# A change to a kernel

A Trainium2 kernel in raw Bass for eight cores. Each change is traced through the code before it is run; then its result is given, and at the end why.

## The inputs

From the reference program:

~~~python
D_MODEL = 1024
BATCH = 4
SEQ = 4096
DEPTH = 1
MEM_LEN = 256
HEAD_DIM = 64
N_ATTN_HEADS = 8
ATTN_WIDTH = N_ATTN_HEADS * HEAD_DIM
CONV_WIDTH = D_MODEL - ATTN_WIDTH
MIX_WIDTH = ATTN_WIDTH + CONV_WIDTH
IN_PROJ_COLS = 3 * ATTN_WIDTH + 3 * CONV_WIDTH
DILATED_PATTERNS = ((128, 1), (512, 4), (2048, 16))
SEQ_PAD_MULT = max(w for w, _ in DILATED_PATTERNS)
N_BUCKETS = 32
BUCKET_MAX_EXACT = N_BUCKETS // 2
BUCKET_MAX_DISTANCE = 2048
SHORT_CONV_K = 3
FFN_CONV_K = 3
D_FF = 2816
N_MEM_HEADS = 4
MEM_HEAD_DIM = D_MODEL // N_MEM_HEADS
EPS = 1e-6
def setup_inputs(seed: int = 0) -> dict:
    key = jax.random.key(seed)
    ks = iter(jax.random.split(key, 32))
    f32 = jnp.float32
    L = DEPTH
    def dense(shape, fan_in):
        return jax.random.normal(next(ks), shape, f32) * fan_in ** -0.5
    def gain(shape):
        return 1.0 + 0.02 * jax.random.normal(next(ks), shape, f32)
    return {
        "x": jax.random.normal(next(ks), (BATCH, SEQ, D_MODEL), f32),
        "mem": jax.random.normal(next(ks), (BATCH, MEM_LEN, D_MODEL), f32),
        "rel_bias": 0.2 * jax.random.normal(next(ks), (N_ATTN_HEADS, N_BUCKETS), f32),
        "g_mix": gain((L, D_MODEL)),
        "w_in": dense((L, D_MODEL, IN_PROJ_COLS), D_MODEL),
        "w_short_conv": dense((L, SHORT_CONV_K, CONV_WIDTH), SHORT_CONV_K),
        "g_attn_out": gain((L, ATTN_WIDTH)),
        "g_conv_out": gain((L, CONV_WIDTH)),
        "w_out": dense((L, MIX_WIDTH, D_MODEL), MIX_WIDTH),
        "g_xattn": gain((L, D_MODEL)),
        "g_mem": gain((L, D_MODEL)),
        "w_xq": dense((L, D_MODEL, D_MODEL), D_MODEL),
        "w_xk": dense((L, D_MODEL, D_MODEL), D_MODEL),
        "w_xv": dense((L, D_MODEL, D_MODEL), D_MODEL),
        "w_xo": dense((L, D_MODEL, D_MODEL), D_MODEL),
        "g_ffn": gain((L, D_MODEL)),
        "w_up": dense((L, D_MODEL, 2 * D_FF), D_MODEL),
        "w_ffn_conv": dense((L, FFN_CONV_K, 2 * D_FF), FFN_CONV_K),
        "b_ffn_conv": 0.02 * jax.random.normal(next(ks), (L, 2 * D_FF), f32),
        "w_down": dense((L, D_FF, D_MODEL), D_FF),
        "g_final": gain((D_MODEL,)),
    }
~~~

## The kernel

This version passes the check below. Parts that the changes do not touch are left out, as marked.

~~~python
import math
from contextlib import ExitStack
import numpy as np
import concourse.bass as bass
import concourse.mybir as mybir
from concourse.bass_utils import run_bass_kernel_spmd
F32, BF16 = mybir.dt.float32, mybir.dt.bfloat16
AF = mybir.ActivationFunctionType
ALU = mybir.AluOpType
P = 128
# ... lines 11 to 17 stand in the diff
NPAIR, NSLOT = 22, 3
DOWN_ORDER = (3, 4, 5, 6, 7, 0, 1, 2)
EPS = 1e-6
NV = 240
C_GMIX, C_GX, C_GMEM, C_GFFN, C_GFIN, C_GATT, C_GCONV, C_WSC, C_WFC, C_BFC, C_FLAG, C_EPS, C_TINY = \
    0, 8, 16, 24, 32, 40, 44, 48, 60, 192, 236, 237, 238
SB0 = 16512
def cols(start, step, count):
    return slice(start, start + step * (count - 1) + 1, step)
# ... lines 27 to 29 left out
        self.past = {}
    def wait_ge(self, sem, v):
        if v > self.past.get(sem.name, 0):
            self.e.wait_ge(sem, v)
            self.past[sem.name] = v
def build_program():
    nc = bass.Bass("TRN2", target_bir_lowering=False)
    def din(name, shape):
        return nc.dram_tensor(name, shape, F32, kind="ExternalInput").ap()
    xT = din("xT", [1024, 4096]).rearrange("(c p) t -> p c t", p=128)
# ... lines 40 to 46 left out
    w_out_d = din_w("w_out", [1024, 1024])
    w_xq_d = din_w("w_xq", [1024, 1024])
    w_xk_d = din_w("w_xk", [1024, 1024])
    w_xv_d = din_w("w_xv", [1024, 1024])
    w_xo_d = din_w("w_xo", [1024, 1024])
# ... lines 52 to 58 stand in the diff
    def sb(name, off, ncols, dt=F32):
        return nc.alloc_sbuf_tensor_at(name, [128, ncols], dt, offset=SB0 + off).ap()
    def v3(ap, a):
# ... lines 62 to 147 stand in the diff
    s_og, s_oadd = sem("oproj_pe"), sem("oadd_dve")
    s_xsq, s_xst, s_xln, s_xrs, s_hq = sem("xsq_act"), sem("xstat_pe"), sem("xln_act"), sem("xrstd_act"), sem("hq_dve")
    s_qg, s_qea, s_qed = sem("xq_pe"), sem("xqevac_act"), sem("xqevac_dve")
    s_sc, s_xe, s_dn, s_dln, s_drd = sem("xscore_pe"), sem("xexp_act"), sem("xden_pe"), sem("xdenln_act"), sem("xdenrec_act")
    s_xav, s_ox, s_xg, s_xadd = sem("xav_pe"), sem("ox_dve"), sem("xo_pe"), sem("xadd_dve")
    s_fsq, s_fst, s_fln, s_frs, s_hf = sem("fsq_act"), sem("fstat_pe"), sem("fln_act"), sem("frstd_act"), sem("hf_dve")
    s_hf0 = sem("hf0_dve")
    s_up, s_t0, s_tp1, s_tp2, s_si, s_ab = (sem("up_pe"), sem("tap0_act"), sem("tap1_dve"), sem("tap2_dve"),
# ... lines 156 to 165 stand in the diff
        kind, i, t0, n = BL[j]
        first = t0 if kind == "c" else (2048 if i == 0 else t0)
        return list(range(first // 128, (t0 + n) // 128))
    def order_of(j):
# ... lines 170 to 193 stand in the diff
    for j, order in enumerate(orders):
        for what, k in order:
# ... lines 196 to 199 left out
            elif what in ("V", "K", "Q", "B", "C", "X", "M"):
# ... lines 201 to 203 left out
                if what in ("V", "K", "Q", "M"):
                    on = "dve" if what == "K" and BL[j][0] == "c" else "act"
# ... lines 206 to 226 stand in the diff
    for hp in range(4):
        n_grp = 0
# ... lines 229 to 245 left out
        batches.append(dict(hp=hp, kind="x", no=0, di=0, units=[u], first=True, last=True))
# ... lines 247 to 250 left out
    N_BT, N_GR = len(batches), n_grp
    hp_end = [max(i for i, b_ in enumerate(batches) if b_["hp"] == hp) + 1 for hp in range(4)]
    hp_grp = [batches[hp_end[hp] - 1]["grp"] + 1 for hp in range(4)]
    up_items = [(q, b_) for b_ in range(NFB) for q in (0, 1)]
    up_items += [(q, b_) for q in range(2, NPAIR - 3) for b_ in range(NFB)]
    up_items += [(q, b_) for b_ in range(NFB) for q in range(NPAIR - 3, NPAIR)]
# ... lines 257 to 262 stand in the diff
        lo_, hi_ = 5632 * pos, 5632 * (pos + 1)
        need = [up_no[q, NFB - 1] + 1 for q in range(NPAIR - 3, NPAIR) if lo_ < 4096 * (q % NSLOT + 1) and 4096 * (q % NSLOT) < hi_]
# ... lines 265 to 277 left out
        for oc in range(8):
# ... lines 279 to 281 left out
        for oc in range(8):
# ... lines 283 to 294 left out
        for oc in range(8):
# ... lines 296 to 302 left out
    for m, (j, oc) in enumerate(down_items):
        bank_no["down", j, oc] = m % 6
        bank_no["zst", j] = 6 + j % 2
    def ps(key, n, c0=0):
# ... lines 307 to 309 left out
    def _(t):
# ... lines 311 to 316 left out
        def run(out, pairs):
            for i, (lhsT, rhs) in enumerate(pairs):
                m = t.matmul(out, lhsT=lhsT, rhs=rhs, start=i == 0, stop=i == len(pairs) - 1)
            return m
# ... lines 321 to 371 left out
        def qk(n):
# ... lines 373 to 377 left out
            for ui, us in enumerate(bt["units"]):
                for u in us:
                    k0 = u["r"] + u["d"] * u["m0"]
# ... lines 381 to 397 stand in the diff
            if bt["first"]:
# ... lines 399 to 423 stand in the diff
                for h in range(2):
                    free[b0 + h] = (s_acc, bt["grp"] + 1)
# ... lines 426 to 439 left out
        ostat(0)
        for j, (e0, n) in enumerate(EB):
            if j + 1 < NEB:
                ostat(j + 1)
            pe.wait_ge(s_mx, 2 * j + 2)
# ... lines 445 to 451 stand in the diff
            pe.wait_ge(s_xsq, j + 1)
            b = bank_no["xst", j]
# ... lines 454 to 456 left out
        for j, (e0, n) in enumerate(EB):
# ... lines 458 to 475 left out
            for hd in range(4):
# ... lines 477 to 483 left out
                for dc in range(2):
                    b = take(bank_no["xav", j, hd, dc])
                    c0 = (2 * hd + dc) * 128
# ... lines 487 to 490 left out
            for oc in range(8):
                b = take(bank_no["xo", j, oc])
# ... lines 493 to 499 stand in the diff
            free[b] = (s_fln, j + 1)
        fstat(0)
# ... lines 502 to 521 left out
        for m, (j, oc) in enumerate(down_items):
# ... lines 523 to 536 left out
    def _(a):
        act = Eng(a)
        def rstd(key, n, dim, ln, rs, ln_sem, ln_val, rs_sem):
            a.activation(out=ln[:, 0:n], in_=ps(key, n), func=AF.Ln, scale=1.0 / dim, bias=vcol(C_EPS)).then_inc(ln_sem, 1)
            act.wait_ge(ln_sem, ln_val)
            return a.activation(out=rs[:, 0:n], in_=ln[:, 0:n], func=AF.Exp, scale=-0.5).then_inc(rs_sem, 1)
        def sq_of(k):
            m = norm_no[k]
            act.wait_ge(s_st1, m - 1)
            if k == "m":
                act.wait_ge(d_mem, 16)
# ... lines 548 to 555 stand in the diff
            act.wait_ge(s_st1, m)
            act.wait_ge(s_h1, m - 1)
            rstd(("st", k), 256 if k == "m" else BL[k][3], 1024.0, rstd1, rstd1, s_ln1, m, s_rs1)
        def evac(j, what, k):
            kind, i, t0, n = BL[j]
# ... lines 561 to 569 stand in the diff
                out, src_ = vm3[:, :, (k - 4) * 256:(k - 3) * 256], v3(src(512), 2)
            elif what == "K":
                c0 = max(t0, 2048 if kind == "o" else 0)
# ... lines 573 to 579 stand in the diff
            x = tab[:, 1536 * hp:1536 * (hp + 1)]
            a.activation(out=x, in_=x, func=AF.Exp).then_inc(s_T, 1)
        sq_of(0)
        ln_of(0)
        for j in range(NB):
            n = BL[j][3]
            for what, k in orders[j]:
# ... lines 587 to 590 left out
                elif what == "C":
# ... lines 592 to 594 left out
                    a.activation(out=c_sb[:, 0:n], in_=ps((j, what, k), n), func=AF.Copy).then_inc(s_c1, 1)
                    if j == NB - 1:
                        table(k)
                elif what in ("V", "K", "Q", "M") and ev_no[j, what, k][0] == "act":
                    evac(j, what, k)
# ... lines 600 to 611 stand in the diff
                act.wait_ge(s_qk, n + 1)
                if n >= 4:
                    act.wait_ge(s_av, n - 3)
                if n == 0:
                    act.wait_ge(s_pg1, N_PG)
                b0 = 2 * (n % 2)
# ... lines 618 to 626 left out
        def onorm(j):
            e0, n = EB[j]
            for half, src in enumerate((attnT3, convT3)):
# ... lines 630 to 635 left out
                act.wait_ge(s_ors, m)
                rstd(("ost", j, half), n, 512.0, lnb2, (rsa, rsc)[half], s_oln, m + 1, s_ors)
# ... lines 638 to 647 stand in the diff
            rstd(("xst", j), n, 1024.0, lnb2, rsx, s_xln, j + 1, s_xrs)
        act.wait_ge(s_ost, 2 * NEB)
# ... lines 650 to 652 left out
        for j, (e0, n) in enumerate(EB):
# ... lines 654 to 669 left out
            for hd in range(4):
# ... lines 671 to 675 left out
                a.activation(out=lnx[:, 0:n], in_=ps(("dn", j, hd), n), func=AF.Ln).then_inc(s_dln, 1)
                act.wait_ge(s_dln, m + 1)
# ... lines 678 to 691 stand in the diff
        def silu(i):
            n = fblk[up_items[i][1]][1]
            act.wait_ge(s_tp2, 2 * i + 1)
            a.activation(out=tg[i % 2][:, 0:n], in_=tg[i % 2][:, 0:n], func=AF.Silu).then_inc(s_si, 1)
# ... lines 696 to 708 left out
        for m, (j, oc) in enumerate(down_items):
            f0, n = fblk[j]
            act.wait_ge(s_dadd, m + 1)
            if m == 0:
# ... lines 713 to 724 stand in the diff
        def scaled(out3, src3, nch, gain, rs):
            for c in range(nch):
                i = v.scalar_tensor_tensor(out=out3[:, c, :], in0=src3[:, c, :], scalar=vcol(gain + c), in1=rs,
                                           op0=ALU.mult, op1=ALU.mult)
            return i
# ... lines 730 to 735 stand in the diff
            if k == "m":
                dve.wait_ge(d_mem, 16)
                scaled(memn3, ms3, 8, C_GMEM, rstd1[:, 0:256]).then_inc(s_h1, 1)
                dve.wait_ge(s_h1, m)
                for i in range(4):
# ... lines 741 to 750 stand in the diff
            u, wc = ub[:, oc, :], C_WSC + oc * 3
# ... lines 752 to 771 left out
        for j in range(NB):
            kind, i, t0, n = BL[j]
            for what, k in orders[j]:
                if what == "h":
                    h_of(k)
                elif what == "K" and ev_no[j, what, k][0] == "dve":
                    dve.wait_ge(s_pg1, pg_no[j, what, k])
# ... lines 779 to 785 stand in the diff
            dve.wait_ge(s_av, batches.index(bt) + 1)
            b0 = 4 + 2 * (gr % 2)
            src = v3(psall[:, b0 * 512:b0 * 512 + 1024], 2)
            if bt["hp"] >= 2:
                dve.wait_ge(s_attn, 2 * (bt["hp"] - 1))
# ... lines 791 to 814 stand in the diff
            dve.wait_ge(s_e, n + 1)
            if bt["kind"] == "x":
                dve.wait_ge(s_T, 5)
                v.tensor_tensor(out=p_[:, 0:20], in0=p_[:, 0:20], in1=xtab[:, 20 * bt["hp"]:20 * bt["hp"] + 20],
                                op=ALU.mult).then_inc(s_p, 1)
# ... lines 820 to 847 left out
        for j, (e0, n) in enumerate(EB):
            if j + 1 < NEB:
                onorm(j + 1)
# ... lines 851 to 857 stand in the diff
            dve.wait_ge(s_xrs, j + 1)
# ... lines 859 to 865 stand in the diff
                dve.wait_ge(s_sc, 8 * j)
            for oc in range(1, 8, 2):
                dve.wait_ge(s_qg, 8 * j + oc + 1)
                v.tensor_copy(out=qx3[:, oc, 0:n], in_=ps(("xq", j, oc), n)).then_inc(s_qed, 1)
# ... lines 870 to 872 left out
            for hd in range(4):
                m = 4 * j + hd
                for dc in range(2):
                    dve.wait_ge(s_drd, m + 1)
                    dve.wait_ge(s_xav, 2 * m + dc + 1)
                    v.tensor_tensor(out=hq3[j % 2][:, 2 * hd + dc, 0:n], in0=ps(("xav", j, hd, dc), n), in1=rdx[:, 0:n],
# ... lines 879 to 895 stand in the diff
        fnorm(0)
        for i, (q, j) in enumerate(up_items):
# ... lines 898 to 904 left out
            for half, fc, tt in ((0, q, tg[i % 2]), (1, 22 + q, tv[i % 2])):
                dve.wait_ge(s_tp1, 2 * i + half + 1)
                v.scalar_tensor_tensor(out=tt[:, 0:n], in0=ps(("up", q, j, half), n, 2), scalar=vcol(C_WFC + fc * 3 + 2),
                                       in1=tt[:, 0:n], op0=ALU.mult, op1=ALU.add).then_inc(s_tp2, 1)
        def znorm(j):
            f0, n = fblk[j]
# ... lines 911 to 923 stand in the diff
        znorm(NFB - 1)
    @block.gpsimd
    def _(g):
        pool = Eng(g)
        def load_w(k):
            c0 = 512 * W_COL[k]
# ... lines 930 to 936 stand in the diff
        for no, j, k in m_no:
            if k > 0:
# ... lines 939 to 951 stand in the diff
        def load_pair(q):
            g.dma_start(out=wup3[q % NSLOT], in_=w_up_d[:, q, :].rearrange("p (a b) -> p a b", a=16)).then_inc(d_wup[q % NSLOT], 16)
        def load_down(oc):
            g.dma_start(out=wdn3[oc], in_=w_down_d[:, oc, :].rearrange("p (a b) -> p a b", a=NPAIR)).then_inc(d_wdn[oc], 16)
# ... lines 956 to 970 left out
    def _(sy):
# ... lines 972 to 1016 stand in the diff
def _t5_bucket_np(dist):
# ... lines 1018 to 1042 left out
    x, mem = f(x), f(mem)
    rel_bias = f(rel_bias)
    vecs = np.zeros((128, NV), np.float32)
# ... lines 1046 to 1075 left out
        m.update(xT=xTl, memT=np.ascontiguousarray(mem[b].T), vecs=v)
# ... lines 1077 to 1089 left out
~~~

## The check

Each version is built for the chip and then run in the instruction-level simulator with its race detector on. The run must end, and the outputs must be finite and agree with the reference within bounds. A version can fail by a data race, a semaphore race, a deadlock, NaN or inf, wrong values, a read of memory that it has not written, or a refusal by the build. The simulator fills memory that was never written with NaN and refuses most reads of bytes that still belong to an earlier tile. The race detector takes semaphore waits and drains, with what follows from them, as order. Queue order serves between TensorE's matmuls and transposes, except in the row-tile case below; on another engine it does not order a compute instruction's write after an earlier compute instruction's read, whatever the distance. It also counts as data races, when nothing orders them, two engines on one PSUM bank and 32-partition quadrant, reads included; two matmuls from different row tiles of one tiling mode into one bank and quadrant; and two Pool instructions in which different Q7 cores both read or both write the same 16 partitions, the cores being counted from each operand's start partition. A wait on an engine's compute instruction covers its earlier compute instructions. Most reads of SBUF or PSUM bytes last written under another tensor's name are refused, padding included.

## Change 1, to the kernel above

~~~diff
--- before.py
+++ after.py
@@ -11,7 +11,7 @@
 E0, NE = 2046, 2050
 EB = [(0, 412), (412, 410), (822, 410), (1232, 410), (1642, 408)]
 NEB, EBW = 5, 412
-CTX = [(512 * i, 512) for i in range(4)]
+CTX = [(0, 256), (256, 512), (768, 512), (1280, 512), (1792, 256)]
 OWN = [(2036, 396), (2432, 384), (2816, 512), (3328, 384), (3712, 384)]
 MAXN = 512
 FBW, NFB = 410, 5
@@ -52,7 +52,7 @@
     w_up_d = din("w_up", [22 * 128, 2048]).rearrange("(a p) n -> p a n", p=128)
     w_down_d = din("w_down", [8 * 128, 2816]).rearrange("(a p) n -> p a n", p=128)
     yT = nc.dram_tensor("yT", [1024, 2048], F32, kind="ExternalOutput").ap().rearrange("(c p) t -> p c t", p=128)
-    vscr = nc.dram_tensor("vscr", [4096, 512], BF16, kind="Internal").ap()
+    vscr = nc.dram_tensor("vscr", [4, 4096, 192], BF16, kind="Internal").ap()
     stack = ExitStack()
     def sem(name):
         return stack.enter_context(nc.semaphore(name))
@@ -62,86 +62,86 @@
         return ap.rearrange("p (a b) -> p a b", a=a)
     vecs = sb("vecs", 0, NV)
     ones = sb("ones", 960, 128, BF16)
-    kT3 = v3(sb("kT", 1216, 4 * 4096, BF16), 4)
-    convT3 = v3(sb("convT", 33984, 4 * NE, BF16), 4)
-    qT_all = sb("qT", 50400, 4 * NE, BF16)
-    qT = [qT_all[:, NE * (3 - hp):NE * (4 - hp)] for hp in range(4)]
-    V1 = v3(sb("V1", 66816, 18 * 512, BF16), 144)
+    kT3 = v3(sb("kT", 1344, 4 * 4096, BF16), 4)
+    convT3 = v3(sb("convT", 34112, 4 * NE, BF16), 4)
+    qT3 = v3(sb("qT", 50528, 4 * NE, BF16), 4)
     kmT3 = v3(sb("kmT", 204640, 8 * 256, BF16), 8)
     vm3 = v3(sb("vm", 208736, 2 * 1024, BF16), 2)
     G_V, G_K, G_Q, G_B, G_C, G_X = 0, 1, 2, 3, 4, 5
     W_COL = {G_V: 2, G_K: 1, G_Q: 0, G_B: 3, G_C: 4, G_X: 5}
-    w_in3 = [v3(sb(f"w_in{g}", 85504 + 8192 * g, 8 * 512, BF16), 8) for g in range(6)]
-    xs = sb("xs", 134656, 8 * MAXN)
-    sq1 = sb("sq1", 151040, 8 * MAXN, BF16)
-    hN = [sb(f"hN{i}", (167680, 159232)[i], 8 * MAXN, BF16) for i in range(2)]
-    vst = [sb(f"vst{i}", 175872 + 1024 * i, 512, BF16) for i in range(3)]
-    c_sb = sb("c_sb", 178944, MAXN)
-    ub = v3(sb("ub", 180992, 4 * 516), 4)
-    ms3 = v3(sb("mstage", 180992, 8 * 256), 8)
-    t1 = sb("t1", 189248, MAXN)
-    rstd1 = sb("rstd1", 191296, MAXN)
-    wm3 = v3(sb("wm", 193344, 8 * 256, BF16), 8)
-    memn3 = v3(sb("memn", 197440, 8 * 256, BF16), 8)
-    V4 = v3(sb("V4", 85504, 22 * 512, BF16), 176)
-    V16 = v3(sb("V16", 134656, 32 * 512, BF16), 256)
-    tab = sb("tab", 192288, 24 * 256, BF16)
-    xtab = sb("xtab", 132928, 80, BF16)
-    e_sb = [sb(f"e_sb{i}", 167680 + 2048 * i, 1024, BF16) for i in range(4)]
-    acc3 = [v3(sb(f"acc{i}", (108288, 175872)[i], 2 * NE), 2) for i in range(2)]
-    flags = sb("flags", 133120, 64, BF16)
+    w_in3 = [v3(sb(f"w_in{g}", 66944 + 8192 * g, 8 * 512, BF16), 8) for g in range(6)]
+    xs = [sb(f"xs{i}", 116096 + 16384 * i, 8 * MAXN) for i in range(2)]
+    sq1 = sb("sq1", 148864, 8 * MAXN, BF16)
+    hN = [sb(f"hN{i}", 157056 + 8192 * i, 8 * MAXN, BF16) for i in range(2)]
+    NVST = {"c": 2, "o": 3}
+    vst = {"c": [sb(f"vstc{i}", 173440 + 1536 * i, 768, BF16) for i in range(2)],
+           "o": [sb(f"vsto{i}", 176512 + 1536 * i, 768, BF16) for i in range(3)]}
+    c_sb = sb("c_sb", 181120, MAXN)
+    ub = v3(sb("ub", 183168, 4 * 516), 4)
+    ms3 = v3(sb("mstage", 183168, 8 * 256), 8)
+    t1 = sb("t1", 191424, MAXN)
+    rstd1 = sb("rstd1", 193472, MAXN)
+    wm3 = v3(sb("wm", 195520, 8 * 256, BF16), 8)
+    memn3 = v3(sb("memn", 199616, 8 * 256, BF16), 8)
+    Vt3 = [v3(sb(f"V{i}", (116096, 66944)[i], 72 * 192, BF16), 72) for i in range(2)]
+    tab = sb("tab", 148864, 24 * 256, BF16)
+    xtab = sb("xtab", 198080, 80, BF16)
+    e_sb = [sb(f"e_sb{i}", 165248 + 2048 * i, 1024, BF16) for i in range(4)]
+    acc3 = [v3(sb(f"acc{i}", (173440, 94592)[i], 2 * NE), 2) for i in range(2)]
+    rec = sb("rec", 189856, NE)
     attnT3 = kT3[:, :, 0:NE]
-    xall3 = v3(sb("xres", 59072, 8 * NE), 8)
-    w_out3 = v3(sb("w_out_sb", 134656, 8 * 1024, BF16), 8)
-    w_xq3 = v3(sb("w_xq_sb", 151040, 8 * 1024, BF16), 8)
-    w_xo3 = v3(sb("w_xo_sb", 167680, 8 * 1024, BF16), 8)
-    mixed3 = [v3(sb(f"mixed{i}", 184064 + 6592 * i, 8 * EBW, BF16), 8) for i in range(2)]
-    hq3 = [v3(sb(f"hq{i}", 184064 + 6592 * i, 8 * EBW, BF16), 8) for i in range(2)]
-    qx3 = v3(sb("qx", 197248, 8 * EBW, BF16), 8)
-    sq2 = v3(sb("sq2", 124704, 8 * EBW, BF16), 8)
-    pTx3 = [v3(sb(f"pTx{i}", 131296 + 1664 * i, 2 * EBW, BF16), 2) for i in range(2)]
-    rsa = sb("rsa", 50400, EBW)
-    rsc = sb("rsc", 52064, EBW)
-    lnb2 = sb("lnb2", 53728, EBW)
-    rsx = sb("rsx", 55392, EBW)
-    lnx = sb("lnx", 50400, EBW)
-    rdx = sb("rdx", 52064, EBW)
-    wup3 = [v3(sb(f"wup{i}", 1216 + 4096 * i, 2 * 8 * 128, BF16), 16) for i in range(NSLOT)]
-    hf3 = [v3(sb(f"hf{i}", 13504 + 6592 * i, 8 * (FBW + 2), BF16), 8) for i in range(NFB)]
-    wdn3 = [v3(sb(f"wdn{i}", 1216 + 5632 * i, NPAIR * 128, BF16), NPAIR) for i in range(8)]
-    act_off = [124672 + 9024 * i for i in range(9)] + [46464]
-    actp = [v3(sb(f"act{i}", act_off[i], 11 * FBW, BF16), 11) for i in range(10)]
-    tg = [sb(f"tg{i}", 205888 + 1664 * i, FBW) for i in range(2)]
-    tv = [sb(f"tv{i}", 209216 + 1664 * i, FBW) for i in range(2)]
-    sqf3 = v3(sb("sqf", 46464, 8 * (FBW + 2), BF16), 8)
-    lnf = sb("lnf", 196864, FBW + 2)
-    rsf = sb("rsf", 198528, FBW + 2)
-    sqz3 = v3(sb("sqz", 205888, 8 * FBW, BF16), 8)
-    lnz = [sb(f"lnz{i}", act_off[2 * i], FBW) for i in range(NFB)]
-    rsz = [sb(f"rsz{i}", act_off[2 * i] + 1664, FBW) for i in range(NFB)]
-    def act_of(j, q):
-        return actp[2 * j + q // 11][:, q % 11, :]
+    xb3 = [v3(sb(f"xb{j}", (116096, 129280, 66944, 80128, 173440)[j], 8 * EB[j][1]), 8) for j in range(5)]
+    wo_off = (111008, 113056, 143744, 145792, 161344, 198272, 200320, 202368)
+    w_out2 = [sb(f"w_out{kc}", wo_off[kc], 1024, BF16) for kc in range(8)]
+    w_xq3 = v3(sb("w_xq_sb", 50528, 8 * 1024, BF16), 8)
+    w_xo3 = v3(sb("w_xo_sb", 94592, 8 * 1024, BF16), 8)
+    mixed3 = [v3(sb(f"mixed{i}", (148864, 165248)[i], 8 * EBW, BF16), 8) for i in range(2)]
+    hq3 = [v3(sb(f"hq{i}", (148864, 165248)[i], 8 * EBW, BF16), 8) for i in range(2)]
+    qx3 = v3(sb("qx", 155456, 8 * EBW, BF16), 8)
+    sq2 = v3(sb("sq2", 189856, 8 * EBW, BF16), 8)
+    pTx3 = [v3(sb(f"pTx{i}", (163392, 186496)[i], 2 * EBW, BF16), 2) for i in range(2)]
+    rsa = sb("rsa", 5472, EBW)
+    rsc = sb("rsc", 7136, EBW)
+    lnb2 = sb("lnb2", 196448, EBW)
+    rsx = sb("rsx", 188160, EBW)
+    lnx = sb("lnx", 198272, EBW)
+    rdx = sb("rdx", 199936, EBW)
+    wup3 = [v3(sb(f"wup{i}", 1344 + 4096 * i, 2 * 8 * 128, BF16), 16) for i in range(NSLOT)]
+    hf3 = [v3(sb(f"hf{i}", 13632 + 6592 * i, 8 * (FBW + 2), BF16), 8) for i in range(NFB)]
+    wdn3 = [v3(sb(f"wdn{i}", 1344 + 5632 * i, NPAIR * 128, BF16), NPAIR) for i in range(8)]
+    act_off = [lo + 832 * i for lo, hi in ((46592, 66944), (93312, 116096), (193152, 212832), (142464, 173440))
+               for i in range((hi - lo) // 832)]
+    actp = [sb(f"act{i}", act_off[i], FBW, BF16) for i in range(NPAIR * NFB)]
+    tg = [sb(f"tg{i}", 186496 + 1664 * i, FBW) for i in range(2)]
+    tv = [sb(f"tv{i}", 189824 + 1664 * i, FBW) for i in range(2)]
+    sqf3 = v3(sb("sqf", 142464, 8 * EBW, BF16), 8)
+    lnf = sb("lnf", 149056, EBW)
+    rsf = sb("rsf", 150720, EBW)
+    sqz3 = v3(sb("sqz", 186496, 8 * FBW, BF16), 8)
+    rsz = [sb(f"rsz{i}", act_off[2 * i], FBW) for i in range(NFB)]
     psall = stack.enter_context(nc.psum_tensor("psall", [128, 4096], F32))
     def bank(i, n, c0=0):
         return psall[:, i * 512 + c0:i * 512 + c0 + n]
     def vcol(c):
         return vecs[:, c:c + 1]
-    d_vecs, d_x, d_mem = sem("d_vecs"), sem("d_x"), sem("d_mem")
+    d_vecs, d_mem = sem("d_vecs"), sem("d_mem")
+    d_x = [sem(f"d_x{i}") for i in range(2)]
     d_win = [sem(f"d_win{g}") for g in range(6)]
     d_wm = sem("d_wm")
-    d_v16, d_v4, d_tab, d_xtab = sem("d_v16"), sem("d_v4"), sem("d_tab"), sem("d_xtab")
-    d_vst = [sem(f"d_vst{i}") for i in range(3)]
-    d_vctx, d_vown = sem("d_vctx"), sem("d_vown")
+    d_V = [sem(f"d_V{i}") for i in range(2)]
+    d_tab, d_xtab = sem("d_tab"), sem("d_xtab")
+    d_vst = {k: [sem(f"d_vst{k}{i}") for i in range(NVST[k])] for k in "co"}
     d_wout, d_wxq, d_wxo = sem("d_wout"), sem("d_wxq"), sem("d_wxo")
     d_xres = [sem(f"d_xres{j}") for j in range(NEB)]
     d_wup = [sem(f"d_wup{i}") for i in range(NSLOT)]
     d_wdn = [sem(f"d_wdn{i}") for i in range(8)]
     d_y = sem("d_y")
     s_ones = sem("s_ones")
+    s_vone = sem("vone_dve")
     s_sq1, s_st1, s_ln1, s_rs1, s_h1 = sem("sq1_act"), sem("stat1_pe"), sem("ln1_act"), sem("rstd1_act"), sem("h1_dve")
     s_pg1, s_ea1, s_ed1 = sem("proj_pe"), sem("projevac_act"), sem("projevac_dve")
     s_c1, s_u1, s_k1, s_cv1, s_halo = sem("csb_act"), sem("u_dve"), sem("convtap_dve"), sem("conv_dve"), sem("halo_dve")
-    s_T, s_vini = sem("T_act"), sem("vinit_dve")
+    s_T = sem("T_act")
     s_qk, s_e, s_p, s_av, s_acc = sem("qk_pe"), sem("exp_act"), sem("p_dve"), sem("av_pe"), sem("acc_dve")
     s_aln, s_ard, s_attn = sem("denln_act"), sem("denrec_act"), sem("attn_dve")
     s_osq, s_ost, s_oln, s_ors, s_mx = sem("osq_act"), sem("ostat_pe"), sem("oln_act"), sem("orstd_act"), sem("mixed_dve")
@@ -156,10 +156,10 @@
                                             sem("silu_act"), sem("act_pool"))
     s_dg, s_dadd = sem("down_pe"), sem("dadd_dve")
     s_zsq, s_zst, s_zln, s_zrs, s_z = sem("zsq_act"), sem("zstat_pe"), sem("zln_act"), sem("zrstd_act"), sem("z_dve")
-    BL = []
+    BL = [("c", 0) + CTX[0]]
     for i in range(5):
         if i < 4:
-            BL.append(("c", i) + CTX[i])
+            BL.append(("c", i + 1) + CTX[i + 1])
         BL.append(("o", i) + OWN[i])
     NB = len(BL)
     def tiles_of(j):
@@ -170,24 +170,18 @@
         kind, i, t0, n = BL[j]
         vs = [("V", t_) for t_ in tiles_of(j)]
         ks = [("K", oc) for oc in range(4)]
+        early, late = [("sq", j + 1)], [("st", j + 1), ("ln", j + 1), ("h", j + 1)]
+        m = [[("M", k)] for k in range(8)]
         if kind == "c":
-            if i == 0:
-                return vs + [("sq", 1)] + ks + [("st", 1), ("ln", 1), ("h", 1)]
-            m = [[("M", 4 * (i - 1) + k)] for k in range(2)] if i <= 2 else [[], []]
-            return [("h", j + 1)] + vs + m[0] + ks + m[1]
+            own = {2: m[0] + m[1], 3: m[4] + m[5]}.get(i, [])
+            return early + vs[0:2] + late + vs[2:] + own + ks
         qs = [("Q", oc) for oc in range(4)]
         gs = [[("B", oc), ("C", oc), ("X", oc)] for oc in range(4)]
-        m = [[("M", 4 * (i - 1) + 2 + k)] for k in range(2)] if 1 <= i <= 2 else [[], []]
+        own = {1: m[2] + m[3], 2: m[6] + m[7]}.get(i, [])
+        mem = [("sq", "m"), ("st", "m"), ("ln", "m"), ("h", "m")] if i == 0 else []
         if i == 4:
-            return vs + ks + qs + gs[0] + gs[1] + gs[2] + gs[3]
-        if i == 3:
-            return [("sq", j + 1)] + vs + [("st", j + 1), ("ln", j + 1)] + ks + [("h", j + 1)] + qs + gs[0] + gs[1] + gs[2] + gs[3]
-        nxt = [("sq", j + 2)], [("st", j + 2), ("ln", j + 2)]
-        if i == 0:
-            return ([("sq", "m")] + vs + [("st", "m"), ("ln", "m"), ("h", "m"), ("sq", j + 1)] + ks + [("st", j + 1), ("ln", j + 1)]
-                    + [("h", j + 1)] + qs + gs[0] + gs[1] + nxt[0] + gs[2] + nxt[1] + gs[3])
-        return ([("sq", j + 1)] + vs + [("st", j + 1), ("ln", j + 1)] + m[0] + ks + m[1] + [("h", j + 1)] + qs + gs[0] + gs[1]
-                + nxt[0] + gs[2] + nxt[1] + gs[3])
+            early, late = [], []
+        return vs + mem + ks + qs + own + gs[0] + early + gs[1] + gs[2] + late + gs[3]
     orders = [order_of(j) for j in range(NB)]
     norm_no, pg_no, bank_no, ev_no = {0: 1}, {}, {("st", 0): 0}, {}
     n_bank, n_ev = 1, {"act": 0, "dve": 0}
@@ -206,21 +200,18 @@
                     n_ev[on] += 1
                     ev_no[j, what, k] = (on, n_ev[on])
     own_no = {j: BL[j][1] for j in range(NB) if BL[j][0] == "o"}
-    vt_list = [(j, t_) for j in range(NB) for t_ in tiles_of(j)]
-    vt_no = {t_: k for k, (j, t_) in enumerate(vt_list)}
     N_PG, N_CV = len(pg_no), 20
-    def v_dst(t_):
-        if t_ >= 14:
-            return V1[:, 8 * (t_ - 14):8 * (t_ - 14) + 8, :]
-        return v3(vst[t_ % 3], 8)
-    def stores_of(i):
-        return len(range(i, 14, 3))
+    vt_list = {k: [t_ for j in range(NB) if BL[j][0] == k for t_ in tiles_of(j)] for k in "co"}
+    def v_stage(t_):
+        k = "c" if t_ < 16 else "o"
+        m = vt_list[k].index(t_)
+        return k, m % NVST[k], m // NVST[k]
     def v_tile(d, r, m0):
         if d == 1:
-            return V1, 8 * (m0 // 128 - 14), m0 >= 2048
+            return m0 // 128 - 14
         if d == 4:
-            return V4, 8 * (r - 2 if m0 == 256 else 2 + 4 * ((m0 - 384) // 128) + r), m0 >= 512
-        return V16, 8 * (16 * (m0 // 128) + r), m0 >= 128
+            return 18 + (r - 2 if m0 == 256 else 2 + 4 * ((m0 - 384) // 128) + r)
+        return 40 + 16 * (m0 // 128) + r
     def unit(d, r, m0, col, n, q0, o0, ostep):
         return dict(d=d, r=r, m0=m0, col=col, n=n, q0=r + d * q0 - E0, o0=o0, ostep=ostep)
     batches = []
@@ -257,6 +248,10 @@
     up_no = {it: i for i, it in enumerate(up_items)}
     N_UP = len(up_items)
     fblk = [(b_ * FBW, min(FBW, 2048 - b_ * FBW)) for b_ in range(NFB)]
+    def act_of(j, q):
+        return actp[up_no[q, j]]
+    def out_of(j, oc):
+        return xb3[j][:, oc, EB[j][1] - fblk[j][1]:EB[j][1]]
     down_items = [(b_, oc) for b_ in range(NFB) for oc in DOWN_ORDER]
     wdn_after = []
     for pos in range(8):
@@ -381,17 +376,14 @@
                     for h in range(2):
                         m = t.matmul(bank(2 * (n % 2) + h, u["n"], 256 * ui + u["col"]),
                                      lhsT=kT3[64 * h:64 * h + 64, bt["hp"], cols(k0, u["d"], 128)],
-                                     rhs=qT[bt["hp"]][64 * h:64 * h + 64, cols(u["q0"], u["d"], u["n"])], start=True, stop=True)
+                                     rhs=qT3[64 * h:64 * h + 64, bt["hp"], cols(u["q0"], u["d"], u["n"])], start=True, stop=True)
             m.then_inc(s_qk, 1)
             for h in range(2):
                 free[2 * (n % 2) + h] = (s_e, n + 1)
         def out_cols(bt, o, u):
-            if bt["kind"] != "c":
-                return o[:, u["o0"]:u["o0"] + u["n"]]
-            o = o.rearrange("p (r n) -> p n r", r=16)
-            if u["ostep"] == 1:
-                return o[:, u["o0"] // 16:(u["o0"] + u["n"]) // 16, :]
-            return o[:, :, cols(u["o0"], 4, 4)]
+            if bt["kind"] == "d":
+                return o[:, cols(u["r"] % 4, 4, 128)]
+            return o[:, cols(u["o0"], u["ostep"], u["n"])]
         def av(n):
             bt = batches[n]
             b0 = 4 + 2 * (bt["grp"] % 2)
@@ -399,25 +391,19 @@
                 take(b0)
                 take(b0 + 1)
             pe.wait_ge(s_p, n + 1)
-            pe.wait_ge(s_vini, 1)
+            pe.wait_ge(d_V[bt["hp"] % 2], 16 * 9 * (bt["hp"] // 2 + 1))
             w = 10 if bt["kind"] == "x" else 512
             p_ = e_sb[n % 4]
+            V = Vt3[bt["hp"] % 2]
             opened = not bt["first"]
             for ui, us in enumerate(bt["units"]):
                 for k, u in enumerate(us):
-                    V, row, own = v_tile(u["d"], u["r"], u["m0"])
-                    if u["d"] == 4:
-                        pe.wait_ge(d_v4, 16 * 6)
-                    if u["d"] == 16:
-                        pe.wait_ge(d_v16, 32)
                     end = bt["last"] and ui == len(bt["units"]) - 1 and k == len(us) - 1
                     c0 = 256 * ui + u["col"]
-                    for b in range(2):
-                        for h in range(2):
-                            one = ones[:, 0:64] if own else flags
-                            m = t.matmul(out_cols(bt, bank(b0 + b, 512)[64 * h:64 * h + 64, :], u),
-                                         lhsT=one if b else V[:, row + 2 * bt["hp"] + h, :],
-                                         rhs=p_[:, w * h + c0:w * h + c0 + u["n"]], start=not opened, stop=end)
+                    for h in range(2):
+                        m = t.matmul(out_cols(bt, bank(b0 + h, 512), u),
+                                     lhsT=V[:, v_tile(u["d"], u["r"], u["m0"]), 64 * h:64 * h + 128],
+                                     rhs=p_[:, w * h + c0:w * h + c0 + u["n"]], start=not opened, stop=end)
                     opened = True
             m.then_inc(s_av, 1)
             if bt["last"]:
@@ -445,7 +431,7 @@
             pe.wait_ge(d_wout, 16)
             for oc in range(8):
                 b = take(bank_no["op", j, oc])
-                run(bank(b, n), [(w_out3[:, kc, oc * 128:(oc + 1) * 128], mixed3[j % 2][:, kc, 0:n])
+                run(bank(b, n), [(w_out2[kc][:, oc * 128:(oc + 1) * 128], mixed3[j % 2][:, kc, 0:n])
                                  for kc in range(8)]).then_inc(s_og, 1)
                 free[b] = (s_oadd, 8 * j + oc + 1)
         def xstat(j):
@@ -493,7 +479,7 @@
                 run(bank(b, n), [(w_xo3[:, kc, oc * 128:(oc + 1) * 128], hq3[j % 2][:, kc, 0:n]) for kc in range(8)]).then_inc(s_xg, 1)
                 free[b] = (s_xadd, 8 * j + oc + 1)
         def fstat(j):
-            n = fblk[j][1] + 2
+            n = EB[j][1]
             pe.wait_ge(s_fsq, j + 1)
             b = bank_no["fst", j]
             sums(b, sqf3, 8, n, s_fst)
@@ -548,8 +534,8 @@
                 a.activation(out=v3(sq1[:, 0:8 * 256], 8), in_=ms3, func=AF.Square).then_inc(s_sq1, 1)
             else:
                 n = BL[k][3]
-                act.wait_ge(d_x, 16 * (k + 1))
-                a.activation(out=sq1[:, 0:8 * n], in_=xs[:, 0:8 * n], func=AF.Square).then_inc(s_sq1, 1)
+                act.wait_ge(d_x[k % 2], 16 * (k // 2 + 1))
+                a.activation(out=sq1[:, 0:8 * n], in_=xs[k % 2][:, 0:8 * n], func=AF.Square).then_inc(s_sq1, 1)
         def ln_of(k):
             m = norm_no[k]
             act.wait_ge(d_vecs, 16)
@@ -561,9 +547,12 @@
             act.wait_ge(s_pg1, pg_no[j, what, k])
             src = lambda w: ps((j, what, k), w)
             if what == "V":
-                if 3 <= k < 14:
-                    act.wait_ge(d_vst[k % 3], 16 * (k // 3))
-                out, src_ = v_dst(k), v3(src(512), 8)
+                s_, m, past = v_stage(k)
+                act.wait_ge(s_vone, 1)
+                if past > 0:
+                    act.wait_ge(d_vst[s_][m], 16 * past)
+                out = vst[s_][m].rearrange("p (a b c) -> p a b c", a=4, b=3)[:, :, 0:3:2, :]
+                src_ = src(512).rearrange("p (a b c) -> p a b c", a=4, b=2)
             elif what == "M" and k < 4:
                 out, src_ = kmT3[:, 2 * k:2 * k + 2, :], v3(src(512), 2)
             elif what == "M":
@@ -573,7 +562,7 @@
                 out, src_ = kT3[:, k, c0:t0 + n], src(t0 + n - c0)
             else:
                 c0 = max(t0, E0)
-                out, src_ = qT[k][:, c0 - E0:t0 + n - E0], src(t0 + n - c0)
+                out, src_ = qT3[:, k, c0 - E0:t0 + n - E0], src(t0 + n - c0)
             a.activation(out=out, in_=src_, func=AF.Copy).then_inc(s_ea1, 1)
         def table(hp):
             act.wait_ge(d_tab, 16)
@@ -600,12 +589,16 @@
         act.wait_ge(d_xtab, 16)
         a.activation(out=xtab, in_=xtab, func=AF.Exp).then_inc(s_T, 1)
         def recip_of(hp):
-            den = acc3[hp % 2][:, 1, :]
+            acc = acc3[hp % 2]
             act.wait_ge(s_acc, hp_grp[hp])
-            for k, (c0, c1) in enumerate(((0, 1026), (1026, NE))):
-                a.activation(out=den[:, c0:c1], in_=den[:, c0:c1], func=AF.Ln, bias=vcol(C_TINY)).then_inc(s_aln, 1)
-                act.wait_ge(s_aln, 2 * hp + k + 1)
-                a.activation(out=den[:, c0:c1], in_=den[:, c0:c1], func=AF.Exp, scale=-1.0).then_inc(s_ard, 1)
+            for h in range(2):
+                den = acc[64 - 64 * h:128 - 64 * h, h, :]
+                a.activation(out=den, in_=den, func=AF.Ln, bias=vecs[64 - 64 * h:128 - 64 * h, C_TINY:C_TINY + 1]).then_inc(s_aln, 1)
+                act.wait_ge(s_aln, 2 * hp + h + 1)
+                act.wait_ge(s_attn, max(0, 2 * hp - 1 + h))
+                if hp == 0:
+                    act.wait_ge(s_cv1, N_CV)
+                a.activation(out=rec[64 * h:64 * h + 64, :], in_=den, func=AF.Exp, scale=-1.0).then_inc(s_ard, 1)
         for hp in range(4):
             for n in range(0 if hp == 0 else hp_end[hp - 1], hp_end[hp]):
                 bt = batches[n]
@@ -638,10 +631,10 @@
         for j in range(NEB):
             onorm(j)
         def xnorm(j):
-            e0, n = EB[j]
+            n = EB[j][1]
             act.wait_ge(s_oadd, 8 * j + 8)
             act.wait_ge(s_xst, j)
-            a.activation(out=sq2[:, :, 0:n], in_=xall3[:, :, e0:e0 + n], func=AF.Square).then_inc(s_xsq, 1)
+            a.activation(out=sq2[:, :, 0:n], in_=xb3[j], func=AF.Square).then_inc(s_xsq, 1)
             act.wait_ge(s_xst, j + 1)
             if j >= 1:
                 act.wait_ge(s_hq, j)
@@ -678,14 +671,14 @@
                 act.wait_ge(s_ox, 2 * m)
                 a.activation(out=rdx[:, 0:n], in_=lnx[:, 0:n], func=AF.Exp, scale=-1.0).then_inc(s_drd, 1)
         def fnorm(j):
-            f0, n = fblk[j]
+            n = EB[j][1]
             act.wait_ge(s_xadd, 8 * j + 8)
             act.wait_ge(s_fst, j)
-            a.activation(out=sqf3[:, :, 0:n + 2], in_=xall3[:, :, f0:f0 + n + 2], func=AF.Square).then_inc(s_fsq, 1)
+            a.activation(out=sqf3[:, :, 0:n], in_=xb3[j], func=AF.Square).then_inc(s_fsq, 1)
             act.wait_ge(s_fst, j + 1)
             if j >= 1:
                 act.wait_ge(s_hf, j)
-            rstd(("fst", j), n + 2, 1024.0, lnf, rsf, s_fln, j + 1, s_frs)
+            rstd(("fst", j), n, 1024.0, lnf, rsf, s_fln, j + 1, s_frs)
         act.wait_ge(s_xst, NEB)
         act.wait_ge(s_xg, 8 * NEB)
         fnorm(0)
@@ -713,12 +706,12 @@
                 act.wait_ge(s_ab, N_UP)
             if m >= 8:
                 act.wait_ge(s_zst, m - 7)
-            a.activation(out=sqz3[:, oc, 0:n], in_=xall3[:, oc, 2 + f0:2 + f0 + n], func=AF.Square).then_inc(s_zsq, 1)
+            a.activation(out=sqz3[:, oc, 0:n], in_=out_of(j, oc), func=AF.Square).then_inc(s_zsq, 1)
             if m >= 8 and m % 8 == 2:
                 act.wait_ge(s_zst, 8 * j)
-                rstd(("zst", j - 1), fblk[j - 1][1], 1024.0, lnz[j - 1], rsz[j - 1], s_zln, j, s_zrs)
+                rstd(("zst", j - 1), fblk[j - 1][1], 1024.0, rsz[j - 1], rsz[j - 1], s_zln, j, s_zrs)
         act.wait_ge(s_zst, 8 * NFB)
-        rstd(("zst", NFB - 1), fblk[NFB - 1][1], 1024.0, lnz[NFB - 1], rsz[NFB - 1], s_zln, NFB, s_zrs)
+        rstd(("zst", NFB - 1), fblk[NFB - 1][1], 1024.0, rsz[NFB - 1], rsz[NFB - 1], s_zln, NFB, s_zrs)
     @block.vector
     def _(v):
         dve = Eng(v)
@@ -730,6 +723,13 @@
         v.memset(ones, 1.0).then_inc(s_ones, 1)
         dve.wait_ge(s_ones, 1)
         dve.wait_ge(d_vecs, 16)
+        for x in vst["o"]:
+            v.memset(x.rearrange("p (a b c) -> p a b c", a=4, b=3)[:, :, 1, :], 1.0)
+        for x in vst["c"]:
+            i = v.tensor_scalar(out=x.rearrange("p (a b c) -> p a b c", a=4, b=3)[:, :, 1, :],
+                                in0=ones[:, 0:64].unsqueeze(1).broadcast_to([128, 4, 64]), scalar1=vcol(C_FLAG), scalar2=None,
+                                op0=ALU.mult)
+        i.then_inc(s_vone, 1)
         def h_of(k):
             m = norm_no[k]
             dve.wait_ge(s_rs1, m)
@@ -741,10 +741,10 @@
                     v.memset(ub[:, i, 0:2], 0.0)
                 return
             n = BL[k][3]
-            dve.wait_ge(d_x, 16 * (k + 1))
+            dve.wait_ge(d_x[k % 2], 16 * (k // 2 + 1))
             if k >= 2:
                 dve.wait_ge(s_pg1, max(pg_no[key] for key in pg_no if key[0] == k - 2))
-            scaled(v3(hN[k % 2][:, 0:8 * n], 8), v3(xs[:, 0:8 * n], 8), 8, C_GMIX, rstd1[:, 0:n]).then_inc(s_h1, 1)
+            scaled(v3(hN[k % 2][:, 0:8 * n], 8), v3(xs[k % 2][:, 0:8 * n], 8), 8, C_GMIX, rstd1[:, 0:n]).then_inc(s_h1, 1)
         def conv(j, oc):
             kind, i, t0, n = BL[j]
             m = own_no[j] * 4 + oc + 1
@@ -779,7 +779,6 @@
                     v.tensor_copy(out=kT3[:, k, t0:t0 + n], in_=ps((j, what, k), n)).then_inc(s_ed1, 1)
                 elif what == "X":
                     conv(j, k)
-        v.tensor_scalar(out=flags, in0=ones[:, 0:64], scalar1=vcol(C_FLAG), scalar2=None, op0=ALU.mult).then_inc(s_vini, 1)
         def gather(gr):
             bt = [b_ for b_ in batches if b_["grp"] == gr][-1]
             acc = acc3[bt["hp"] % 2]
@@ -791,24 +790,19 @@
             if bt["kind"] == "x":
                 x = v.tensor_copy(out=acc[:, :, 0:2], in_=src[:, :, 0:2])
             elif bt["kind"] == "c":
-                o = acc[:, :, 2:NE].rearrange("p a (r n) -> p a r n", r=16)[:, :, :, 32 * bt["no"]:32 * bt["no"] + 32]
-                x = v.tensor_copy(out=o, in_=src.rearrange("p a (r n) -> p a r n", r=16))
+                x = v.tensor_copy(out=acc[:, :, 2 + 512 * bt["no"]:514 + 512 * bt["no"]], in_=src)
             else:
-                o = acc[:, :, 2 + 512 * bt["no"]:514 + 512 * bt["no"]]
+                o = acc[:, :, 2:NE].rearrange("p a (n r) -> p a n r", r=16)[:, :, :, 4 * bt["no"]:4 * bt["no"] + 4]
+                src = src.rearrange("p a (n r) -> p a n r", r=4)
                 dve.wait_ge(s_acc, hp_grp[bt["hp"]] - 5)
                 x = v.tensor_tensor(out=o, in0=src, in1=o, op=ALU.add)
             x.then_inc(s_acc, 1)
         def finish(hp):
             acc = acc3[hp % 2]
-            at = attnT3[:, hp, :]
-            for k in range(2):
-                dve.wait_ge(s_ard, 2 * hp + k + 1)
-                if k == 0:
-                    v.tensor_tensor(out=at[:, 0:2], in0=acc[:, 0, 0:2], in1=acc[:, 1, 0:2], op=ALU.mult)
-                c0 = 2 + 1024 * k
-                v.tensor_tensor(out=at[:, 2:NE].rearrange("p (n r) -> p r n", r=16)[:, 8 * k:8 * k + 8, :],
-                                in0=v3(acc[:, 0, c0:c0 + 1024], 8), in1=v3(acc[:, 1, c0:c0 + 1024], 8),
-                                op=ALU.mult).then_inc(s_attn, 1)
+            for h in range(2):
+                dve.wait_ge(s_ard, 2 * hp + h + 1)
+                r = slice(64 * h, 64 * h + 64)
+                v.tensor_tensor(out=attnT3[r, hp, :], in0=acc[r, h, :], in1=rec[r, :], op=ALU.mult).then_inc(s_attn, 1)
         def weigh(n):
             bt = batches[n]
             p_ = e_sb[n % 4]
@@ -851,7 +845,7 @@
             dve.wait_ge(d_xres[j], 16)
             for oc in range(8):
                 dve.wait_ge(s_og, 8 * j + oc + 1)
-                o = xall3[:, oc, e0:e0 + n]
+                o = xb3[j][:, oc, :]
                 v.tensor_tensor(out=o, in0=ps(("op", j, oc), n), in1=o, op=ALU.add).then_inc(s_oadd, 1)
         def xnorm(j):
             e0, n = EB[j]
@@ -859,7 +853,7 @@
             if j >= 2:
                 dve.wait_ge(s_xg, 8 * (j - 1))
             dve.wait_ge(s_oadd, 8 * j + 8)
-            scaled(hq3[j % 2][:, :, 0:n], xall3[:, :, e0:e0 + n], 8, C_GX, rsx[:, 0:n]).then_inc(s_hq, 1)
+            scaled(hq3[j % 2][:, :, 0:n], xb3[j], 8, C_GX, rsx[:, 0:n]).then_inc(s_hq, 1)
         xnorm(0)
         for j, (e0, n) in enumerate(EB):
             if j >= 1:
@@ -879,17 +873,17 @@
                                     op=ALU.mult).then_inc(s_ox, 1)
             for oc in range(8):
                 dve.wait_ge(s_xg, 8 * j + oc + 1)
-                o = xall3[:, oc, e0:e0 + n]
+                o = xb3[j][:, oc, :]
                 v.tensor_tensor(out=o, in0=ps(("xo", j, oc), n), in1=o, op=ALU.add).then_inc(s_xadd, 1)
         def fnorm(j):
-            f0, n = fblk[j]
+            n = EB[j][1]
             dve.wait_ge(s_frs, j + 1)
             dve.wait_ge(s_xadd, 8 * j + 8)
-            x = scaled(hf3[j][:, :, 0:n + 2], xall3[:, :, f0:f0 + n + 2], 8, C_GFFN, rsf[:, 0:n + 2])
             if j > 0:
-                x.then_inc(s_hf, 1)
+                v.tensor_copy(out=hf3[j][:, :, 0:2], in_=hf3[j - 1][:, :, FBW:FBW + 2])
+                scaled(hf3[j][:, :, 2:n + 2], xb3[j], 8, C_GFFN, rsf[:, 0:n]).then_inc(s_hf, 1)
                 return
-            x.then_inc(s_hf0, 1)
+            scaled(hf3[j][:, :, 0:n], xb3[j], 8, C_GFFN, rsf[:, 0:n]).then_inc(s_hf0, 1)
             dve.wait_ge(s_hf0, 1)
             v.tensor_scalar(out=hf3[0][:, :, 0:2], in0=hf3[0][:, :, 0:2], scalar1=vcol(C_FLAG), scalar2=None,
                             op0=ALU.mult).then_inc(s_hf, 1)
@@ -911,13 +905,13 @@
             dve.wait_ge(s_zrs, j + 1)
             dve.wait_ge(s_zsq, 8 * j + 8)
             for oc in range(8):
-                o = xall3[:, oc, 2 + f0:2 + f0 + n]
+                o = out_of(j, oc)
                 v.scalar_tensor_tensor(out=o, in0=o, scalar=vcol(C_GFIN + oc), in1=rsz[j][:, 0:n], op0=ALU.mult,
                                        op1=ALU.mult).then_inc(s_z, 1)
         for m, (j, oc) in enumerate(down_items):
             f0, n = fblk[j]
             dve.wait_ge(s_dg, m + 1)
-            o = xall3[:, oc, 2 + f0:2 + f0 + n]
+            o = out_of(j, oc)
             v.tensor_tensor(out=o, in0=ps(("down", j, oc), n), in1=o, op=ALU.add).then_inc(s_dadd, 1)
             if m >= 8 and m % 8 == 3:
                 znorm(j - 1)
@@ -930,7 +924,7 @@
             g.dma_start(out=w_in3[k], in_=w_in_d[:, :, c0:c0 + 512]).then_inc(d_win[k], 16)
         load_w(G_V)
         load_w(G_K)
-        pool.wait_ge(d_x, 16)
+        pool.wait_ge(d_x[0], 32)
         for k in (G_Q, G_B, G_C, G_X):
             load_w(k)
         m_no = sorted((pg_no[key], key[0], key[2]) for key in pg_no if key[1] == "M")
@@ -939,13 +933,16 @@
                 pool.wait_ge(s_pg1, m_no[k - 1][0])
             src = w_xk_d if k < 4 else w_xv_d
             g.dma_start(out=wm3, in_=src[:, :, 256 * (k % 4):256 * (k % 4 + 1)]).then_inc(d_wm, 16)
-        pool.wait_ge(s_pg1, m_no[-1][0])
         pool.wait_ge(s_h1, NB + 1)
+        pool.wait_ge(s_st1, NB + 1)
+        pool.wait_ge(s_pg1, max(pg_no[key] for key in pg_no if key[0] == NB - 2))
         g.dma_start(out=tab, in_=tbh).then_inc(d_tab, 16)
         pool.wait_ge(s_pg1, N_PG)
         g.dma_start(out=xtab, in_=xtb).then_inc(d_xtab, 16)
-        pool.wait_ge(s_av, N_BT)
-        g.dma_start(out=w_out3, in_=w_out_d).then_inc(d_wout, 16)
+        pool.wait_ge(s_cv1, N_CV)
+        for kc in range(8):
+            g.dma_start(out=w_out2[kc], in_=w_out_d[:, kc, :]).then_inc(d_wout, 16)
+        pool.wait_ge(s_qk, N_BT)
         g.dma_start(out=w_xq3, in_=w_xq_d).then_inc(d_wxq, 16)
         pool.wait_ge(s_attn, 8)
         g.dma_start(out=w_xo3, in_=w_xo_d).then_inc(d_wxo, 16)
@@ -972,45 +969,60 @@
         sp = Eng(sy)
         def load_x(k):
             t0, n = BL[k][2:]
-            if k > 0:
-                sp.wait_ge(s_h1, norm_no[k] - 1)
-            sy.dma_start(out=v3(xs[:, 0:8 * n], 8), in_=xT[:, :, t0:t0 + n]).then_inc(d_x, 16)
+            if k >= 2:
+                sp.wait_ge(s_h1, norm_no[k - 2])
+            sy.dma_start(out=v3(xs[k % 2][:, 0:8 * n], 8), in_=xT[:, :, t0:t0 + n]).then_inc(d_x[k % 2], 16)
         load_x(0)
         sy.dma_start(out=vecs, in_=vecs_d[:, :]).then_inc(d_vecs, 16)
         load_x(1)
+        load_x(2)
         sy.dma_start(out=ms3, in_=memT).then_inc(d_mem, 16)
         for j in range(NB):
             for what, k in orders[j]:
-                if what == "h" and k != "m" and k + 1 < NB and k >= 1:
-                    load_x(k + 1)
+                if what == "h" and k != "m" and 2 <= k + 2 < NB and k >= 1:
+                    load_x(k + 2)
                 elif what == "V":
                     sp.wait_ge(s_ea1, ev_no[j, what, k][1])
-                    done = d_vst[k % 3] if k < 14 else d_vctx if k < 16 else d_vown
-                    sy.dma_start(out=vscr[128 * k:128 * k + 128, :], in_=v_dst(k)).then_inc(done, 16)
-            if j == NB - 2:
-                sp.wait_ge(s_h1, NB + 1)
-                sp.wait_ge(s_sq1, NB + 1)
-                for i in range(3):
-                    sp.wait_ge(d_vst[i], 16 * stores_of(i))
-                sp.wait_ge(d_vctx, 32)
-                sy.dma_start(out=V16[:, 0:128, :], in_=vscr[0:2048, :].rearrange("(p r) c -> p (r c)", r=16)).then_inc(d_v16, 16)
-        sp.wait_ge(d_vown, 16 * 16)
-        sp.wait_ge(s_pg1, pg_no[NB - 1, "Q", 3])
-        for k in range(5):
-            src = vscr[4 * (384 + 128 * k):4 * (512 + 128 * k), :].rearrange("(p r) c -> p (r c)", r=4)
-            sy.dma_start(out=V4[:, 16 + 32 * k:48 + 32 * k, :], in_=src).then_inc(d_v4, 16)
-            if k == 0:
-                src = vscr[1024:1536, :].rearrange("(p r) c -> p r c", r=4)[:, 2:4, :]
-                sy.dma_start(out=V4[:, 0:16, :], in_=src).then_inc(d_v4, 16)
-        sy.dma_start(out=V16[:, 128:256, :], in_=vscr[2048:4096, :].rearrange("(p r) c -> p (r c)", r=16)).then_inc(d_v16, 16)
+                    s_, m, past = v_stage(k)
+                    sy.dma_start(out=vscr[:, 128 * k:128 * k + 128, :].rearrange("h p c -> p h c"),
+                                 in_=v3(vst[s_][m], 4)).then_inc(d_vst[s_][m], 16)
+        def load_V(hp):
+            done, V, src = d_V[hp % 2], Vt3[hp % 2], vscr[hp]
+            for k in range(2):
+                sy.dma_start(out=V[:, 9 * k:9 * k + 9, :],
+                             in_=src[1792 + 1152 * k:2944 + 1152 * k, :].rearrange("(a p) c -> p a c", p=128)).then_inc(done, 16)
+            sy.dma_start(out=V[:, 18:20, :], in_=src[1024:1536, :].rearrange("(p r) c -> p r c", r=4)[:, 2:4, :]).then_inc(done, 16)
+            for k in range(5):
+                sy.dma_start(out=V[:, 20 + 4 * k:24 + 4 * k, :],
+                             in_=src[1536 + 512 * k:2048 + 512 * k, :].rearrange("(p r) c -> p r c", r=4)).then_inc(done, 16)
+            sy.dma_start(out=V[:, 40:72, :].rearrange("p (m r) c -> p m r c", m=2),
+                         in_=src.rearrange("(m p r) c -> p m r c", m=2, r=16)).then_inc(done, 16)
+        for k in "co":
+            for m in range(NVST[k]):
+                sp.wait_ge(d_vst[k][m], 16 * len(vt_list[k][m::NVST[k]]))
+        sp.wait_ge(s_h1, NB + 1)
+        sp.wait_ge(s_sq1, NB + 1)
+        load_V(0)
+        sp.wait_ge(s_pg1, N_PG)
+        load_V(1)
+        for hp in (2, 3):
+            sp.wait_ge(s_av, hp_end[hp - 2])
+            load_V(hp)
+        def load_res(j):
+            e0, n = EB[j]
+            sy.dma_start(out=xb3[j], in_=xT[:, :, E0 + e0:E0 + e0 + n]).then_inc(d_xres[j], 16)
+        sp.wait_ge(s_av, hp_end[2])
+        load_res(0)
+        load_res(1)
+        sp.wait_ge(s_attn, 6)
+        load_res(4)
         sp.wait_ge(s_av, N_BT)
-        sp.wait_ge(s_attn, 6)
-        for j, (e0, n) in enumerate(EB):
-            sy.dma_start(out=xall3[:, :, e0:e0 + n], in_=xT[:, :, E0 + e0:E0 + e0 + n]).then_inc(d_xres[j], 16)
+        load_res(2)
+        load_res(3)
         for j, (f0, n) in enumerate(fblk):
             for c in range(0, 8, 2):
                 sp.wait_ge(s_z, 8 * j + c + 2)
-                sy.dma_start(out=yT[:, c:c + 2, f0:f0 + n], in_=xall3[:, c:c + 2, 2 + f0:2 + f0 + n]).then_inc(d_y, 16)
+                sy.dma_start(out=yT[:, c:c + 2, f0:f0 + n], in_=xb3[j][:, c:c + 2, EB[j][1] - n:EB[j][1]]).then_inc(d_y, 16)
         sp.wait_ge(d_y, 16 * 4 * NFB)
     stack.close()
     return nc
~~~

### Trace

1. Inventory, in diff order.
 - CTX becomes five blocks, so NB is 10; `vscr` becomes [4, 4096, 192].
 - The SBUF map is rebuilt: two `xs`, `vst` split by "c"/"o", `Vt3` per head pair, `rec`, `xb3`, `w_out2` as eight tensors, `actp` as 110 tensors.
 - Semaphores: `d_x` becomes a pair, the pair `d_V` and `s_vone` are new, `d_vst` is per kind and slot, and `s_vini`, `d_v4`, `d_v16`, `d_vctx` and `d_vown` go.
 - Block orders, V staging and V tile indices change.
 - AV writes one bank per head with ones inside the stationary operand; gather, recip and finish follow.
 - `oproj` reads `w_out2[kc]`.
 - Residual, fnorm, down and znorm use `xb3[j]`.
 - Pool loads `w_out` in eight DMAs; SP loads x two ahead, loads V per hp and loads residuals in parts.

2. Space. The top is `vm3` at 208736 + 4096 = 212832. Adding SB0 16512 gives 229344, below 224 KiB = 229376. `w_in` runs 66944 to 116096, `xs` to 148864, `sq1` to 157056, `hN` to 173440, `vst` to 181120, `memn` to 203712. `act_off` has 24+27+23+37 = 111 entries for 110 tensors. It fits.

3. Does the x prefetch overwrite live data? `load_x(k)` waits `norm_no[k - 2]`, so `xs[0]` is refilled for k=2 after h(0) and for k=4 after h(2). sq(k) precedes h(k) through the stat chain. The Pool's `pool.wait_ge(d_x[0], 32)` needs loads 0 and 2, and h(0) needs no projection weight. For k=9 the load is issued at h(7), in block 6. These waits form no cycle.

4. V staging. Context tile 0 goes to slot 0 with past=0; tile 2 reuses it after `d_vst >= 16`; tile 15 has m=1, past=7. The middle 64 columns are written by DVE, and ACT waits `s_vone` before its own write; SP's store waits `s_ea1`, so it follows both. Own tiles are 16 to 31, with 6, 5 and 5 stores in three slots, matching `len(vt_list[k][m::NVST[k]])`. The waits on every final count precede `load_V(0)`, so DRAM reads follow the writes.

5. `load_V` issues 2+1+5+1 = 9 DMAs, and AV waits `16 * 9 * (bt["hp"] // 2 + 1)`: 144, then 288. The full total is awaited, and hp 2 loads only after `hp_end[0]`. Slot 0 covers `xs`, released by `s_h1` and `s_sq1` at NB+1; slot 1 covers `w_in`, released by N_PG.

6. AV layout. Head 0 takes columns 0:128 (V, then ones) and head 1 takes 64:192 (ones, then V). Numerators are in rows 64h and denominators in 64-64h, as `recip_of` and `finish` index them. Each head's first matmul has start in its own bank, covering all four quadrants; later columns have clear bits and overwrite, as the Trainium skill's PSUM page describes. `finish` has both SBUF inputs on the same start partition. The "d" scatter puts residue r at 2+16n+r, matching the strided `out_cols`. Unit construction is left out and is not guessed at.

7. `rec` reuse: hp=1, h=0 waits `s_attn >= 1`, and h=1 waits 2; hp=3, h=1 waits 6. Each is exactly the previous finish of that half. The `s_cv1` wait releases `ub`, `t1` and `rstd1` beneath `rec`.

8. `tab` lies over `sq1` and `hN0`. Pool waits `s_st1` at NB+1 and the last projection of block 8, the last even block. `acc0` over `vst`, `c_sb` and `ub` is written after `s_av`, which follows V0's load (after all `vst` stores) and `s_p` (after the conv work on DVE).

9. fnorm now copies `hf3[j - 1][:, :, FBW:FBW + 2]`. Is the DVE read after DVE's own write covered? ACT waits `s_hf >= j` before its rstd, and DVE waits `s_frs >= j + 1`, which follows. Columns 410:412 of block 0 are global 410, 411, the halo of block 1. `out_of(0)` is 2:412 and `out_of(4)` is 0:408: correct.

10. `w_out`. Pool issues `for kc in range(8): g.dma_start(out=w_out2[kc], ...).then_inc(d_wout, 16)`. The semaphore climbs to 128, with no wait between the eight DMAs. The PE line, in the context just above the changed matmul, is still `pe.wait_ge(d_wout, 16)`. Then the first `oproj` reads `w_out2[0]` to `w_out2[7]`.

11. What does 16 prove? The DMA page of the Trainium skill says that two DMAs in flight on one semaphore can fill each other's count, and that DMAs through one queue are not ordered in completion. So 16 may be met by any of the eight, or by a mix of their partial increments. Even if the first DMA meets it, kc 1 to 7 are uncovered. No printed line waits on `d_wout` for 128, and later Pool DMAs do not wait on these. Lines before the `oproj` loop are left out, but the printed wait is the one at the use.

12. Does elapsed time close it? The loads start after the projections and the conv work, and attention lies between, so the data will normally be present and values right. Elapsed time is not order, however. The fault is a wait for 16 that eight unordered increments can meet; the unordered reads of kc 1 to 7 follow from it.

13. Remaining places. `w_xq` waits `s_qk` N_BT before covering qT. `w_xo` waits `s_attn` 8 before covering `acc1`. `xb3[4]` waits `s_attn` 6, the last use of `acc0`. `xb3[0]` and `xb3[1]` wait `hp_end[2]`, the last use of V0. `qx` overlaps `w_out2[4]`, and is written after `s_qg`, which follows all `oproj` matmuls on PE. `rsz[j]` covers act entries 2j and 2j+1, both block j, already consumed. These hold.

14. Weighing: one fault is certain on every schedule, the `d_wout` wait of 16 against a total of 128. It is met at the wait itself, so a semaphore race is the likeliest first report; a data race on `w_out2[1..7]` is the close alternative. Wrong values are unlikely given the long delay. The forecast is failure at the first output projection.

Verdict before the run: it fails with a semaphore race (chance of passing: 4 in 100).

### Result

The version failed with a semaphore race.

~~~text
SemaphoreRace: PE (I-3620) waits for semaphore $120 d_wout >= 16, which can be met by Pool (I-12315) (incremented it to 16) and also by Pool (I-12322) (incremented it to 128): on hardware the wait may pass after either.
~~~

## Trying a fix

Steps 10 to 12 found this fault: PE (I-3620) is `pe.wait_ge(d_wout, 16)`, while Pool's eight `w_out2` loads, from I-12315 (count 16) to I-12322 (count 128), share `d_wout` with no wait between them. The repair tried here supplies a wait for the whole total, 128.

~~~diff
--- before.py
+++ after.py
@@ -429,5 +429,5 @@
                 ostat(j + 1)
             pe.wait_ge(s_mx, 2 * j + 2)
-            pe.wait_ge(d_wout, 16)
+            pe.wait_ge(d_wout, 16 * 8)
             for oc in range(8):
                 b = take(bank_no["op", j, oc])
~~~

Eight loads of 16 make 128, so the patched wait passes only when all eight have landed, and every `w_out2[kc]` read follows it. No count is added and no space changes. The eight loads are issued after `s_cv1` and need nothing from the output projection, so no cycle arises. The remaining risk is a second fault in the rebuilt memory map or in left-out lines that the first report hid, such as a load over bytes still read. Chance of passing: 66 in 100.

The patched version passed the check.

The run confirms that a wait for the whole total clears the semaphore race and that no second fault hid behind it in the simulator; the patched version was not run on a chip. The patch cures the fault. It gives up only a start of the first output projection before all eight `w_out2` slices have landed, and the split into eight loads stays.

## Why change 1 failed

A wait on a semaphore that several DMAs in flight share proves that the data has landed only when it asks for their full total. The DMA page of the Trainium skill gives the rule: such DMAs can fill each other's count.

In the passing kernel before the change, one DMA filled `w_out3`, so 16 was the full count and the same wait was sound.

A chip is exposed too: by that page completion is not ordered either, so PE could read a slice not yet loaded. The long attention phase makes this unlikely in practice (not run).

The trace in hindsight. The forecast was right about the failure and its kind. Steps 10 and 11 decided it.

Step 11's "kc 1 to 7 are uncovered" holds, since it is said for the case where the first DMA meets the wait. Step 12's "the unordered reads of kc 1 to 7" and step 14's "`w_out2[1..7]`" drop that condition and are short by one slice: any DMA, or a mix, may meet the wait, so kc 0 is uncovered as well and the exposed set is 0 to 7.

Step 6 left unit construction open because its lines are not printed. The patched version, with only the wait raised, passed. For the simulator that bears out the outcome of the space, V, `rec` and residual checks of steps 2 to 9 and 13, though not each argument in them.

To carry over. When one DMA is split into several on the same semaphore with no wait between them, recount the total and raise every wait that guards the data to it (here 16 to 128), because a smaller count does not say which transfer has landed.
